# A change to a kernel

A Trainium2 kernel in raw Bass for eight cores. Each change is traced through the code before it is run; then its result is given, and at the end why.

## The reference

~~~python
import jax, jax.numpy as jnp
from jax import lax
import numpy as np
D_MODEL = 1024
BATCH = 16
SEQ = 2048
DEPTH = 2
N_MIXERS = 2
N_HGRN_LAYERS = (DEPTH + N_MIXERS - 1) // N_MIXERS
N_CONV_LAYERS = DEPTH // N_MIXERS
MEM_LEN = 256
HGRN_HEADS = 8
HGRN_DIM = D_MODEL // HGRN_HEADS
HGRN_CHUNK = 64
CONV_WIDTH = 31
XATTN_HEADS = 4
XATTN_DIM = D_MODEL // XATTN_HEADS
D_FF = 2816
RMS_EPS = 1e-6
LN_EPS = 1e-5
kernel_name = "hgrn2_conformer_conv_interleaved_macaron_memxattn"
def rms_norm(x, g):
    xf = x.astype(jnp.float32)
    y = xf * lax.rsqrt(jnp.mean(xf * xf, axis=-1, keepdims=True) + RMS_EPS)
    return (y * g.astype(jnp.float32)).astype(x.dtype)
def layer_norm(x, g, b):
    xf = x.astype(jnp.float32)
    mu = jnp.mean(xf, axis=-1, keepdims=True)
    var = jnp.mean(jnp.square(xf - mu), axis=-1, keepdims=True)
    y = (xf - mu) * lax.rsqrt(var + LN_EPS)
    return (y * g.astype(jnp.float32) + b.astype(jnp.float32)).astype(x.dtype)
def swiglu_ffn(h, w_in, w_out):
    gate, up = jnp.split(h @ w_in, 2, axis=-1)
    return (jax.nn.silu(gate) * up) @ w_out
def hgrn2_mixer(h, w_in, head_norm, w_out, lb):
    B, S, D = h.shape
    n_chunks = S // HGRN_CHUNK
    f32 = jnp.float32
    q, f, i, g = jnp.split(h @ w_in, 4, axis=-1)
    q = jax.nn.silu(q.astype(f32))
    ff = f.astype(f32)
    lbf = lb.astype(f32)
    log_forget = jnp.log(lbf + (1.0 - lbf) * jax.nn.sigmoid(ff))
    k = (1.0 - lbf) * jax.nn.sigmoid(-ff)
    v = i.astype(f32)
    def to_chunks(t):
        return t.reshape(B, n_chunks, HGRN_CHUNK, HGRN_HEADS, HGRN_DIM).transpose(1, 0, 3, 2, 4)
    causal = jnp.tril(jnp.ones((HGRN_CHUNK, HGRN_CHUNK), dtype=bool))
    def chunk_step(state, inp):
        qb, kb, vb, gb = inp
        G = jnp.cumsum(gb, axis=2)
        o_inter = jnp.einsum('bhtk,bhkv->bhtv', qb * jnp.exp(G), state)
        diff = G[:, :, :, None, :] - G[:, :, None, :, :]
        decay = jnp.exp(jnp.where(causal[None, None, :, :, None], diff, -jnp.inf))
        scores = jnp.einsum('bhtk,bhsk,bhtsk->bhts', qb, kb, decay)
        o_intra = jnp.einsum('bhts,bhsv->bhtv', scores, vb)
        G_last = G[:, :, -1:, :]
        k_dec = kb * jnp.exp(G_last - G)
        new_state = state * jnp.exp(G_last[:, :, 0, :, None]) + jnp.einsum('bhsk,bhsv->bhkv', k_dec, vb)
        return new_state, o_inter + o_intra
    state0 = jnp.zeros((B, HGRN_HEADS, HGRN_DIM, HGRN_DIM), f32)
    _, o = lax.scan(chunk_step, state0, (to_chunks(q), to_chunks(k), to_chunks(v), to_chunks(log_forget)))
    o = o.transpose(1, 0, 3, 2, 4).reshape(B, S, HGRN_HEADS, HGRN_DIM).astype(h.dtype)
    o = rms_norm(o, head_norm.reshape(HGRN_HEADS, HGRN_DIM)).reshape(B, S, D)
    o = o * jax.nn.silu(g)
    return o @ w_out
def conformer_conv_mixer(h, w_in, b_in, dw, dw_b, ln_g, ln_b, w_out, b_out):
    D = h.shape[-1]
    a, gate = jnp.split(h @ w_in + b_in, 2, axis=-1)
    u = a * jax.nn.sigmoid(gate)
    u = lax.conv_general_dilated(
        u, dw.astype(u.dtype)[:, None, :], window_strides=(1,),
        padding=[(CONV_WIDTH - 1, 0)],
        dimension_numbers=('NWC', 'WIO', 'NWC'), feature_group_count=D) + dw_b
    u = jax.nn.silu(layer_norm(u, ln_g, ln_b))
    return u @ w_out + b_out
def memory_cross_attention(h, mem_n, wq, wkv, wo):
    B, S, D = h.shape
    q = (h @ wq).reshape(B, S, XATTN_HEADS, XATTN_DIM)
    k, v = jnp.split(mem_n @ wkv, 2, axis=-1)
    k = k.reshape(B, MEM_LEN, XATTN_HEADS, XATTN_DIM)
    v = v.reshape(B, MEM_LEN, XATTN_HEADS, XATTN_DIM)
    s = jnp.einsum('bshd,bmhd->bhsm', q, k).astype(jnp.float32) * (XATTN_DIM ** -0.5)
    p = jax.nn.softmax(s, axis=-1).astype(v.dtype)
    o = jnp.einsum('bhsm,bmhd->bshd', p, v).reshape(B, S, D)
    return o @ wo
def setup_inputs(seed: int = 0) -> dict:
    key = jax.random.key(seed)
    ks = iter(jax.random.split(key, 40))
    D, F, L = D_MODEL, D_FF, DEPTH
    nA, nB = N_HGRN_LAYERS, N_CONV_LAYERS
    def w(shape, fan_in):
        return jax.random.normal(next(ks), shape, jnp.float32) * (fan_in ** -0.5)
    def gain(shape):
        return 1.0 + 0.02 * jax.random.normal(next(ks), shape, jnp.float32)
    def bias(shape):
        return 0.02 * jax.random.normal(next(ks), shape, jnp.float32)
    return {
        "x": jax.random.normal(next(ks), (BATCH, SEQ, D), jnp.float32),
        "mem": jax.random.normal(next(ks), (BATCH, MEM_LEN, D), jnp.float32),
        "ffn1_norm": gain((L, D)),
        "ffn1_w_in": w((L, D, 2 * F), D),
        "ffn1_w_out": w((L, F, D), F),
        "mix_norm": gain((L, D)),
        "hgrn_w_in": w((nA, D, 4 * D), D),
        "hgrn_head_norm": gain((nA, D)),
        "hgrn_w_out": w((nA, D, D), D),
        "hgrn_lb_logits": 0.1 * jax.random.normal(next(ks), (nA + 1, D), jnp.float32),
        "conv_w_in": w((nB, D, 2 * D), D),
        "conv_b_in": bias((nB, 2 * D)),
        "conv_dw": w((nB, CONV_WIDTH, D), CONV_WIDTH),
        "conv_dw_b": bias((nB, D)),
        "conv_ln_g": gain((nB, D)),
        "conv_ln_b": bias((nB, D)),
        "conv_w_out": w((nB, D, D), D),
        "conv_b_out": bias((nB, D)),
        "xattn_norm": gain((L, D)),
        "xattn_wq": w((L, D, D), D),
        "xattn_wkv": w((L, D, 2 * D), D),
        "xattn_wo": w((L, D, D), D),
        "ffn2_norm": gain((L, D)),
        "ffn2_w_in": w((L, D, 2 * F), D),
        "ffn2_w_out": w((L, F, D), F),
        "mem_norm": gain((D,)),
        "final_norm": gain((D,)),
    }
def reference(x, mem, ffn1_norm, ffn1_w_in, ffn1_w_out, mix_norm,
              hgrn_w_in, hgrn_head_norm, hgrn_w_out, hgrn_lb_logits,
              conv_w_in, conv_b_in, conv_dw, conv_dw_b, conv_ln_g, conv_ln_b, conv_w_out, conv_b_out,
              xattn_norm, xattn_wq, xattn_wkv, xattn_wo,
              ffn2_norm, ffn2_w_in, ffn2_w_out, mem_norm, final_norm):
    mem_n = rms_norm(mem, mem_norm)
    lower_bounds = jnp.cumsum(jax.nn.softmax(hgrn_lb_logits.astype(jnp.float32), axis=0), axis=0)
    h = x
    for layer in range(DEPTH):
        h = h + 0.5 * swiglu_ffn(rms_norm(h, ffn1_norm[layer]), ffn1_w_in[layer], ffn1_w_out[layer])
        hn = rms_norm(h, mix_norm[layer])
        j = layer // N_MIXERS
        if layer % N_MIXERS == 0:
            mixed = hgrn2_mixer(hn, hgrn_w_in[j], hgrn_head_norm[j], hgrn_w_out[j], lower_bounds[j])
        else:
            mixed = conformer_conv_mixer(hn, conv_w_in[j], conv_b_in[j], conv_dw[j], conv_dw_b[j],
                                         conv_ln_g[j], conv_ln_b[j], conv_w_out[j], conv_b_out[j])
        h = h + mixed.astype(h.dtype)
        h = h + memory_cross_attention(rms_norm(h, xattn_norm[layer]), mem_n,
                                       xattn_wq[layer], xattn_wkv[layer], xattn_wo[layer])
        h = h + 0.5 * swiglu_ffn(rms_norm(h, ffn2_norm[layer]), ffn2_w_in[layer], ffn2_w_out[layer])
    return rms_norm(h, final_norm)
~~~

## The kernel

This version passes the check below. Parts that the changes do not touch are left out, as marked.

~~~python
import numpy as np
import concourse.bass as bass
import concourse.mybir as mybir
from concourse.bass_utils import run_bass_kernel_spmd
F32 = mybir.dt.float32
BF16 = mybir.dt.bfloat16
AF = mybir.ActivationFunctionType
ALU = mybir.AluOpType
D = 1024
KC = 8
FF = 2816
FC = 22
# ... lines 13 to 16 left out
RMS_EPS = 1e-6
# ... lines 18 to 38 left out
    def matmul(self, out, lhsT, rhs, start, stop):
        k = 4.0 if rhs.dtype == F32 else 1.0
        self._set(max(60.0, k * cols(rhs) * 0.4167 + 4), 230.0)
    def transpose(self, out, in_, identity):
        k = 4.0 if in_.dtype == F32 else 1.0
        self._set(max(60.0, k * in_.shape[0] * 0.4167 + 8), 230.0)
    def activation(self, out, in_, func, bias=0.0, scale=1.0, accum_out=None):
        p = sum(0.0 if type(a) in (int, float) else 93.0 for a in (bias, scale))
        q = 0.0 if accum_out is None else 190.0
        self._set(90 + p + q + 0.833 * cols(in_), 180.0, TABLES.get(func, 0))
    def _dve(self, n, rate, fixed=160.0):
        self._set(fixed + n * rate, 90.0)
    def tensor_tensor(self, out, in0, in1, op):
        self._dve(cols(out), 0.52 if narrow(out, in0, in1) else 1.04)
    def scalar_tensor_tensor(self, out, in0, scalar, in1, op0, op1):
        self._dve(cols(out), 1.04, 120.0 if cols(out) <= 128 else 160.0)
    def tensor_scalar(self, out, in0, scalar1, scalar2, op0, op1=None):
        two = 0.5 if onchip(out, in0) else 1.0
        self._dve(cols(out), 1.04 * two * (0.5 if narrow(out, in0) else 1.0))
    def tensor_copy(self, out, in_):
        two = 0.5 if onchip(out, in_) else 1.0
        self._dve(cols(out), 1.04 * two * (0.5 if narrow(out, in_) else 1.0))
    def reciprocal(self, out, in_):
        self._dve(cols(out), 6.25)
    def tensor_tensor_scan(self, out, data0, data1, initial, op0, op1):
        self._dve(cols(out), 2.12)
    def tensor_reduce(self, out, in_, op, axis):
        self._dve(cols(in_), 1.04)
    def memset(self, ap, value):
        self._dve(cols(ap), 0.52)
    def affine_select(self, out, in_, pattern, compare_op, fill, base, channel_multiplier):
        self._dve(cols(out), 1.04)
    def dma_start(self, out, in_, allow_slow_non_contiguous=False):
        n = out.shape[0] * cols(out)
        self._set(60.0, 2000.0 + n * 4 / 230.0)
# ... lines 74 to 106 left out
class Prog:
# ... lines 108 to 125 left out
    def op(self, eng, fn, reads=(), writes=(), dma=False):
        idx = len(self.ops)
        deps = set()
        for k in reads:
            w = self.last_w.get(k)
            if w is not None:
                deps.add(w)
        for k in writes:
            w = self.last_w.get(k)
            if w is not None:
                deps.add(w)
            deps.update(self.readers.get(k, ()))
        for k in reads:
            self.readers.setdefault(k, []).append(idx)
        for k in writes:
            self.last_w[k] = idx
            self.readers[k] = []
        deps.discard(idx)
        m = self.meter
        fn(m)
        busy, late = m.busy, m.late
        if dma and eng == "pool":
            busy = 900.0
        elif eng == "pool":
            busy *= 2.0
        self.ops.append(dict(eng=eng, fn=fn, deps=deps, dma=dma, signal=False, busy=busy, late=late, table=m.table))
        return idx
# ... lines 153 to 156 left out
        after = [[] for _ in range(n)]
# ... lines 158 to 160 left out
        at = [0.0] * n
# ... lines 162 to 217 left out
    def emit(self, sems, dma_sems):
# ... lines 219 to 228 left out
        half = len(dma_sems) // 2
        slot_rr = {"sp": 0, "pool": 0}
        for e in ENGS:
            for o in per_eng[e]:
                if o["dma"]:
# ... lines 234 to 237 left out
                    o["sem"] = ("dma", s)
# ... lines 239 to 243 left out
        def semobj(s):
            return dma_sems[s[1]] if s[0] == "dma" else sems[s[1]]
# ... lines 246 to 277 left out
class ABuf:
# ... lines 279 to 289 left out
    def keys(self, lo=0, hi=None):
        hi = self.n if hi is None else hi
        b0 = self.off + lo * self.esz
        b1 = self.off + hi * self.esz
        return [("pg", i) for i in range(b0 // PG, (b1 - 1) // PG + 1)]
# ... lines 295 to 302 left out
    def take(self, n, dtype):
        esz = 4 if dtype == F32 else 2
        nb = (n * esz + PG - 1) // PG * PG
        assert self.off + nb <= self.nbytes, ("arena overflow", self.off, nb, self.nbytes)
        b = ABuf(self.arena, self.off, n, dtype)
        self.off += nb
        return b
def build(T=2048, NSEQ=2, stages=None, dump=None):
    NT = T // 128
    NB = T // 512
    ALL = ["ffn1_0", "mix_0", "xattn_0", "ffn2_0", "ffn1_1", "mix_1", "xattn_1", "ffn2_1", "final"]
    stages = ALL if stages is None else stages
    nc = bass.Bass("TRN2", target_bir_lowering=False)
    def din(name, shape):
        return nc.dram_tensor(name, list(shape), F32, kind="ExternalInput").ap()
# ... lines 318 to 325 left out
    hg_wout_d = din("hgrn_w_out", [1, D, D])
# ... lines 327 to 334 left out
    cv_bout_d = din("conv_b_out", [1, D])
    xa_norm_d = din("xattn_norm", [2, D])
    xa_wq_d = din("xattn_wq", [2, D, D])
    xa_wkv_d = din("xattn_wkv", [2, D, 2 * D])
    xa_wo_d = din("xattn_wo", [2, D, D])
    mem_norm_d = din("mem_norm", [D])
    fin_norm_d = din("final_norm", [D])
# ... lines 342 to 348 stand in the diff
        def sb(name, shape, dt):
            return es.enter_context(nc.sbuf_tensor(name, list(shape), dt))
        h = sb("h", [128, NT, D], F32)
# ... lines 352 to 358 stand in the diff
        onesf = sb("onesf", [128, 128], F32)
        maskT = sb("maskT", [128, 128], BF16)
        rmask = sb("rmask", [128, 512], F32)
        stat = sb("stat", [128, 3, 32], F32)
# ... lines 363 to 371 stand in the diff
        block = es.enter_context(nc.Block())
        P = Prog()
        CV = Carver(arena, ARENA_B)
        CV.base = HNT_B
        hnT_buf = ABuf(arena, 0, KC * T, BF16)
        hnT = hnT_buf.ap.rearrange("p (c t) -> p c t", t=T)
        memt_buf = ABuf(arena, ARENA_B - 8192, 2 * D, F32)
# ... lines 379 to 385 stand in the diff
            return ps[:, b, :]
        def psb16(b):
            return ps[:, b, :].bitcast(BF16)
        for blk in range(NB):
            P.op("sp", lambda e, blk=blk: e.dma_start(out=h[:, blk * 4:(blk + 1) * 4, :], in_=x_d[0, blk * 512:(blk + 1) * 512, :].rearrange("(t p) d -> p t d", p=128)),
                 writes=[("h", blk * 4 + i) for i in range(4)], dma=True)
        P.op("pool", lambda e: e.memset(identf[:], 0.0), writes=["identf"])
        P.op("pool", lambda e: e.affine_select(out=identf[:], in_=identf[:], pattern=[[-1, 128]], compare_op=ALU.not_equal, fill=1.0, base=0, channel_multiplier=1), reads=["identf"], writes=["identf"])
        P.op("pool", lambda e: e.tensor_copy(out=ident[:], in_=identf[:]), reads=["identf"], writes=["ident"])
        P.op("pool", lambda e: e.memset(onesf[:], 1.0), writes=["onesf"])
        P.op("pool", lambda e: e.tensor_copy(out=ones[:], in_=onesf[:]), reads=["onesf"], writes=["ones"])
        P.op("pool", lambda e: e.affine_select(out=onesf[:], in_=onesf[:], pattern=[[1, 128]], compare_op=ALU.is_ge, fill=0.0, base=0, channel_multiplier=-1), reads=["onesf"], writes=["onesf"])
# ... lines 398 to 405 stand in the diff
        load_vec(V_L1, hg_lb_d[1])
        load_vec(V_HN, hg_hn_d[0])
        load_vec(V_BA, cv_bin_d[0, 0:D])
        load_vec(V_BG, cv_bin_d[0, D:2 * D])
        load_vec(V_DWB, cv_dwb_d[0])
        load_vec(V_LNG, cv_lng_d[0])
        load_vec(V_LNB, cv_lnb_d[0])
# ... lines 413 to 419 stand in the diff
            P.op("pe", lambda e, c=c: e.transpose(out=ps[:, b0, c * 32:c * 32 + CW], in_=dwtok[:, c * 128:(c + 1) * 128], identity=identf[0:CW, 0:CW]), reads=dwtok_buf.keys() + ["identf"], writes=psk(b0))
        P.op("dve", lambda e: e.tensor_copy(out=dwT[:], in_=ps[:, b0, 0:256].rearrange("p (c j) -> p c j", j=32)[:, :, 0:CW]), reads=psk(b0), writes=["dwT"])
        def load_gain(slot, src):
# ... lines 423 to 430 stand in the diff
        def begin_norm(gain_src):
            g = gslot[0] % 2
            gslot[0] += 1
            load_gain(g, gain_src)
            return g
        def block_rstd(blk):
# ... lines 437 to 439 left out
            P.op("act", lambda e: e.activation(out=stat[:, 1, c0:c0 + 4], in_=stat[:, 0, c0:c0 + 4], func=AF.Sqrt, bias=RMS_EPS, scale=1.0 / D), reads=[("ss", c) for c in range(c0, c0 + 4)], writes=[("sd", blk)])
            P.op("dve", lambda e: e.reciprocal(out=stat[:, 2, c0:c0 + 4], in_=stat[:, 1, c0:c0 + 4]), reads=[("sd", blk)], writes=[("rstd", blk)])
        def norm_block(blk, g, skip_rstd=False):
            if not skip_rstd:
                block_rstd(blk)
            for tt in range(blk * 4, blk * 4 + 4):
                s = tt % 2
                P.op("dve", lambda e, tt=tt, s=s: e.scalar_tensor_tensor(out=hn_tok[:, s, :], in0=h[:, tt, :], scalar=stat[:, 2, tt:tt + 1], in1=gB[:, g, :], op0=ALU.mult, op1=ALU.mult),
                     reads=[("h", tt), ("rstd", blk), ("gB", g)], writes=[("hn_tok", s)])
                b = P.bank()
                for c in range(KC):
                    P.op("pe", lambda e, c=c, s=s, b=b: e.transpose(out=psb16(b)[:, c * 128:(c + 1) * 128], in_=hn_tok[:, s, c * 128:(c + 1) * 128], identity=ident[:]),
                         reads=[("hn_tok", s), "ident"], writes=psk(b))
                eng = "act" if tt % 2 == 0 else "dve"
                if eng == "act":
                    fn = lambda e, tt=tt, b=b: e.activation(out=hnT[:, :, tt * 128:(tt + 1) * 128], in_=psb16(b).rearrange("p (c t) -> p c t", t=128), func=AF.Copy)
                else:
                    fn = lambda e, tt=tt, b=b: e.tensor_copy(out=hnT[:, :, tt * 128:(tt + 1) * 128], in_=psb16(b).rearrange("p (c t) -> p c t", t=128))
                P.op(eng, fn, reads=psk(b), writes=[k for c in range(KC) for k in hnT_buf.keys(c * T + tt * 128, c * T + (tt + 1) * 128)])
        fin_stage = [ABuf(arena, ARENA_B - 16384 + i * 4096, D, F32) for i in range(2)]
        fin_i = [0]
        def final_block(blk, g, sq_i):
            block_rstd(blk)
            for tt in range(blk * 4, blk * 4 + 4):
                fs = fin_stage[fin_i[0] % 2]
                fin_i[0] += 1
                P.op("dve", lambda e, tt=tt, fs=fs: e.scalar_tensor_tensor(out=fs.ap, in0=h[:, tt, :], scalar=stat[:, 2, tt:tt + 1], in1=gB[:, g, :], op0=ALU.mult, op1=ALU.mult),
                     reads=[("h", tt), ("rstd", blk), ("gB", g)], writes=fs.keys())
                P.op("sp", lambda e, tt=tt, fs=fs: e.dma_start(out=y_d[sq_i, tt * 128:(tt + 1) * 128, :], in_=fs.ap), reads=fs.keys(), writes=[("y", sq_i, tt)], dma=True)
# ... lines 469 to 473 left out
        def wload(dst_ap, src_ap, wkeys):
            P.op("pool", lambda e: e.dma_start(out=dst_ap, in_=src_ap), writes=wkeys, dma=True)
        def add_to_h(tt, half, b):
            P.op("dve", lambda e: e.tensor_tensor(out=h[:, tt, half * 512:(half + 1) * 512], in0=psb(b), in1=h[:, tt, half * 512:(half + 1) * 512], op=ALU.add),
                 reads=psk(b) + [("h", tt)], writes=[("h", tt)])
        def emit_ffn(which, layer, hook):
# ... lines 480 to 482 left out
            NS = 3
            wi = [CV.take(KC * 512, BF16) for _ in range(NS)]
            wo = [CV.take(2 * D, BF16) for _ in range(NS)]
# ... lines 486 to 513 left out
            def outproj(g, blk, a):
# ... lines 515 to 517 left out
                for t4 in range(4):
                    tt = blk * 4 + t4
                    for half in range(2):
                        bo = P.bank()
# ... lines 522 to 540 left out
        def emit_xattn(layer, hook):
# ... lines 542 to 546 left out
            wo = CV.take(KC * D, BF16)
# ... lines 548 to 647 left out
        def emit_conv(hook):
# ... lines 649 to 727 left out
            def normalize_chunk(c):
                n = c % 2
                P.op("dve", lambda e: e.tensor_tensor(out=nrm[n].ap, in0=u2v[:, c, :], in1=meanB.ap, op=ALU.subtract), reads=u2.keys(c * 512, (c + 1) * 512) + meanB.keys(), writes=nrm[n].keys())
                P.op("dve", lambda e: e.tensor_tensor(out=nrm[n].ap, in0=nrm[n].ap, in1=rstdB.ap, op=ALU.mult), reads=nrm[n].keys() + rstdB.keys(), writes=nrm[n].keys())
                P.op("dve", lambda e: e.tensor_scalar(out=nrm[n].ap, in0=nrm[n].ap, scalar1=vecs[:, V_LNG, c:c + 1], scalar2=vecs[:, V_LNB, c:c + 1], op0=ALU.mult, op1=ALU.add),
                     reads=nrm[n].keys() + [("vec", V_LNG), ("vec", V_LNB)], writes=nrm[n].keys())
                P.op("act", lambda e: e.activation(out=yTv[:, c, :], in_=nrm[n].ap, func=AF.Silu), reads=nrm[n].keys(), writes=yT.keys(c * 512, (c + 1) * 512))
            for blk in range(NB):
                bs = P.bank(pin=True)
                bq = P.bank(pin=True)
                pend_stats = [None]
                for c in range(KC):
                    d, dgv = next_dg[0]
                    if not (blk == NB - 1 and c == KC - 1):
# ... lines 742 to 748 left out
                    if pend_out[0] is not None:
                        normalize_chunk(c)
                    P.op("dve", lambda e, b=b, c=c: e.tensor_scalar(out=u2v[:, c, :], in0=psb(b), scalar1=vecs[:, V_DWB, c:c + 1], scalar2=None, op0=ALU.add), reads=psk(b) + [("vec", V_DWB)], writes=u2.keys(c * 512, (c + 1) * 512))
                    P.op("act", lambda e, c=c, d=d: e.activation(out=u2b[d].ap, in_=u2v[:, c, :], func=AF.Copy), reads=u2.keys(c * 512, (c + 1) * 512), writes=u2b[d].keys())
                    P.op("act", lambda e, c=c, d=d: e.activation(out=sq[d].ap, in_=u2v[:, c, :], func=AF.Square), reads=u2.keys(c * 512, (c + 1) * 512), writes=sq[d].keys())
                    if pend_out[0] is not None and c == KC - 1:
                        conv_outproj(pend_out[0])
                        pend_out[0] = None
                    def stats_mm(bs=bs, bq=bq, c=c, d=d):
                        P.op("pe", lambda e: e.matmul(psb(bs), lhsT=ones[:], rhs=u2b[d].ap, start=(c == 0), stop=(c == KC - 1)), reads=u2b[d].keys() + ["ones"], writes=psk(bs))
                        P.op("pe", lambda e: e.matmul(psb(bq), lhsT=ones[:], rhs=sq[d].ap, start=(c == 0), stop=(c == KC - 1)), reads=sq[d].keys() + ["ones"], writes=psk(bq))
                    if pend_stats[0] is not None:
# ... lines 761 to 763 left out
                P.op("act", lambda e, bs=bs: e.activation(out=meanB.ap, in_=psb(bs), func=AF.Copy, scale=1.0 / D), reads=psk(bs), writes=meanB.keys())
                P.op("dve", lambda e: e.tensor_tensor(out=tmpB.ap, in0=meanB.ap, in1=meanB.ap, op=ALU.mult), reads=meanB.keys(), writes=tmpB.keys())
                P.op("dve", lambda e, bq=bq: e.scalar_tensor_tensor(out=tmpB.ap, in0=psb(bq), scalar=1.0 / D, in1=tmpB.ap, op0=ALU.mult, op1=ALU.subtract), reads=psk(bq) + tmpB.keys(), writes=tmpB.keys())
                P.unpin(bs)
                P.unpin(bq)
                P.op("act", lambda e: e.activation(out=tmpB.ap, in_=tmpB.ap, func=AF.Sqrt, bias=LN_EPS), reads=tmpB.keys(), writes=tmpB.keys())
                P.op("dve", lambda e: e.reciprocal(out=rstdB.ap, in_=tmpB.ap), reads=tmpB.keys(), writes=rstdB.keys())
                pend_out[0] = blk
            if hasattr(hook, "pre"):
                for blk in range(NB - 1):
                    hook.pre(blk)
            for c in range(KC):
                normalize_chunk(c)
            conv_outproj(pend_out[0])
            if hasattr(hook, "pre"):
                hook.pre(NB - 1)
            for blk in range(NB):
# ... lines 781 to 961 stand in the diff
                gslot[0] += 1
                load_gain(g, mem_norm_d)
                P.op("sp", lambda e, sq_i=sq_i: e.dma_start(out=memt[:], in_=mem_d[sq_i].rearrange("(t p) d -> p t d", p=128)), writes=memt_buf.keys(), dma=True)
                for mt in range(2):
                    norm_stats(memt[:, mt, :], 16 + mt, memt_buf.keys())
                P.op("act", lambda e: e.activation(out=stat[:, 1, 16:18], in_=stat[:, 0, 16:18], func=AF.Sqrt, bias=RMS_EPS, scale=1.0 / D), reads=[("ss", 16), ("ss", 17)], writes=[("sd", "m")])
                P.op("dve", lambda e: e.reciprocal(out=stat[:, 2, 16:18], in_=stat[:, 1, 16:18]), reads=[("sd", "m")], writes=[("rstd", "m")])
                for mt in range(2):
                    s = mt % 2
                    P.op("dve", lambda e, mt=mt, s=s, g=g: e.scalar_tensor_tensor(out=hn_tok[:, s, :], in0=memt[:, mt, :], scalar=stat[:, 2, 16 + mt:17 + mt], in1=gB[:, g, :], op0=ALU.mult, op1=ALU.mult),
                         reads=memt_buf.keys() + [("rstd", "m"), ("gB", g)], writes=[("hn_tok", s)])
                    b = P.bank()
                    for c in range(KC):
                        P.op("pe", lambda e, c=c, s=s, b=b: e.transpose(out=psb16(b)[:, c * 128:(c + 1) * 128], in_=hn_tok[:, s, c * 128:(c + 1) * 128], identity=ident[:]),
                             reads=[("hn_tok", s), "ident"], writes=psk(b))
                    P.op("dve", lambda e, mt=mt, b=b: e.tensor_copy(out=memnT[:, :, mt * 128:(mt + 1) * 128], in_=psb16(b).rearrange("p (c t) -> p c t", t=128)), reads=psk(b), writes=["memnT"])
# ... lines 978 to 988 left out
            def store_block(blk, sq_i=sq_i):
                for tt in range(blk * 4, blk * 4 + 4):
                    P.op("sp", lambda e, tt=tt: e.dma_start(out=y_d[sq_i, tt * 128:(tt + 1) * 128, :], in_=h[:, tt, :]), reads=[("h", tt)], writes=[("y", sq_i, tt)], dma=True)
            def load_x_block(sq, blk):
                P.op("sp", lambda e: e.dma_start(out=h[:, blk * 4:(blk + 1) * 4, :], in_=x_d[sq, blk * 512:(blk + 1) * 512, :].rearrange("(t p) d -> p t d", p=128)),
                     writes=[("h", blk * 4 + i) for i in range(4)], dma=True)
# ... lines 995 to 1005 left out
            if not seq_stages:
                hk = tail_hook_factory()
                for blk in range(NB):
# ... lines 1009 to 1047 left out
def kernel(**inputs):
    arrs = {k: np.ascontiguousarray(np.asarray(inputs[k], dtype=np.float32)) for k in _IN_NAMES}
    B, T, _ = arrs["x"].shape
# ... lines 1051 to 1060 left out
~~~

## The check

Each version is built for the chip and then run in the instruction-level simulator with its race detector on. The run must end, and the outputs must be finite and agree with the reference within bounds. A version can fail by a data race, a semaphore race, a deadlock, NaN or inf, wrong values, a read of memory that it has not written, or a refusal by the build. The simulator fills memory that was never written with NaN and refuses most reads of bytes that still belong to an earlier tile. The race detector takes semaphore waits and drains, with what follows from them, as order. Queue order serves between TensorE's matmuls and transposes, except in the row-tile case below; on another engine it does not order a compute instruction's write after an earlier compute instruction's read, whatever the distance. It also counts as data races, when nothing orders them, two engines on one PSUM bank and 32-partition quadrant, reads included; two matmuls from different row tiles of one tiling mode into one bank and quadrant; and two Pool instructions in which different Q7 cores both read or both write the same 16 partitions, the cores being counted from each operand's start partition. A wait on an engine's compute instruction covers its earlier compute instructions. Most reads of SBUF or PSUM bytes last written under another tensor's name are refused, padding included.

## Change 1, to the kernel above

~~~diff
--- before.py
+++ after.py
@@ -342,7 +342,7 @@
     y_d = nc.dram_tensor("y", [NSEQ, T, D], F32, kind="ExternalOutput").ap()
     dbg_d = nc.dram_tensor("dbg", [128, 8, 512], F32, kind="ExternalOutput").ap() if dump is not None else None
     HNT_B = KC * T * 2
-    ARENA_B = HNT_B + 84 * 1024
+    ARENA_B = HNT_B + 87 * 1024
     from contextlib import ExitStack
     es = ExitStack()
     with es:
@@ -352,7 +352,7 @@
         arena = sb("arena", [128, ARENA_B // 4], F32)
         gB = sb("gB", [128, 2, D], F32)
         hn_tok = sb("hn_tok", [128, 2, D], BF16)
-        junk = sb("junk", [128, 2, D], BF16)
+        junk = sb("junk", [128, D], BF16)
         ident = sb("ident", [128, 128], BF16)
         identf = sb("identf", [128, 128], F32)
         ones = sb("ones", [128, 128], BF16)
@@ -363,9 +363,7 @@
         vecs = sb("vecs", [128, 16, 8], F32)
         dwT = sb("dwT", [128, KC, CW], F32)
         memnT = sb("memnT", [128, KC, MEM], BF16)
-        stf = sb("stf", [128, 128], F32)
-        stb = sb("stb", [128, 128], BF16)
-        sttmp = sb("sttmp", [128, 128], F32)
+        eg = sb("eg", [128, 3, 4], F32)
         ps = es.enter_context(nc.psum_tensor("ps", [128, 8, 512], F32))
         sems = {e: es.enter_context(nc.semaphore("s_" + e)) for e in ENGS}
         dma_sems = [es.enter_context(nc.semaphore("dq%d" % i)) for i in range(24)]
@@ -379,7 +377,7 @@
         memt = memt_buf.ap.rearrange("p (t d) -> p t d", d=D)
         dwtok_buf = ABuf(arena, ARENA_B - 8192 - 4096, D, F32)
         dwtok = dwtok_buf.ap[0:CW, :]
-        V_LB, V_OML, V_NOML, V_HN, V_BA, V_BG, V_DWB, V_LNG, V_LNB, V_L0, V_L1 = range(11)
+        V_LB, V_OML, V_NOML, V_HN, V_BA, V_BG, V_DWB, V_LNG, V_LNB, V_L0, V_L1, V_BT, V_NH, V_LC = range(14)
         def psk(b):
             return [("ps", b)]
         def psb(b):
@@ -398,8 +396,6 @@
         P.op("pool", lambda e: e.tensor_copy(out=maskT[:], in_=onesf[:]), reads=["onesf"], writes=["maskT"])
         P.op("pool", lambda e: e.memset(rmask[:], 1.0), writes=["rmask"])
         P.op("pool", lambda e: e.memset(rmask[:].rearrange("p (c t) -> p c t", t=128)[:, :, 0:1], 0.0), reads=["rmask"], writes=["rmask"])
-        P.op("pool", lambda e: e.memset(stf[:], 0.0), writes=["stf"])
-        P.op("pool", lambda e: e.memset(stb[:], 0.0), writes=["stb"])
         def load_vec(slot, src):
             P.op("sp", lambda e: e.dma_start(out=vecs[:, slot, :], in_=src.rearrange("(c p) -> p c", p=128), allow_slow_non_contiguous=True), writes=[("vec", slot)], dma=True)
         load_vec(V_L0, hg_lb_d[0])
@@ -413,7 +409,9 @@
         P.op("dve", lambda e: e.tensor_tensor(out=vecs[:, V_LB, :], in0=vecs[:, V_L0, :], in1=vecs[:, V_L1, :], op=ALU.subtract), reads=[("vec", V_L0), ("vec", V_L1)], writes=[("vec", V_LB)])
         P.op("act", lambda e: e.activation(out=vecs[:, V_LB, :], in_=vecs[:, V_LB, :], func=AF.Sigmoid), reads=[("vec", V_LB)], writes=[("vec", V_LB)])
         P.op("dve", lambda e: e.tensor_scalar(out=vecs[:, V_OML, :], in0=vecs[:, V_LB, :], scalar1=-1.0, scalar2=1.0, op0=ALU.mult, op1=ALU.add), reads=[("vec", V_LB)], writes=[("vec", V_OML)])
-        P.op("dve", lambda e: e.tensor_scalar(out=vecs[:, V_NOML, :], in0=vecs[:, V_LB, :], scalar1=1.0, scalar2=-1.0, op0=ALU.mult, op1=ALU.add), reads=[("vec", V_LB)], writes=[("vec", V_NOML)])
+        P.op("dve", lambda e: e.tensor_scalar(out=vecs[:, V_NH, :], in0=vecs[:, V_OML, :], scalar1=-0.5, scalar2=None, op0=ALU.mult), reads=[("vec", V_OML)], writes=[("vec", V_NH)])
+        P.op("dve", lambda e: e.tensor_tensor(out=vecs[:, V_BT, :], in0=vecs[:, V_LB, :], in1=vecs[:, V_NH, :], op=ALU.subtract), reads=[("vec", V_LB), ("vec", V_NH)], writes=[("vec", V_BT)])
+        P.op("act", lambda e: e.activation(out=vecs[:, V_LC, :], in_=vecs[:, V_OML, :], func=AF.Ln, scale=0.5), reads=[("vec", V_OML)], writes=[("vec", V_LC)])
         P.op("sp", lambda e: e.dma_start(out=dwtok[:], in_=cv_dw_d[0]), writes=dwtok_buf.keys(), dma=True)
         b0 = P.bank()
         for c in range(KC):
@@ -423,8 +421,7 @@
             P.op("sp", lambda e: e.dma_start(out=gB[:, slot, :], in_=src.partition_broadcast(128)), writes=[("gB", slot)], dma=True)
         gslot = [0]
         def norm_stats(src_tile_ap, col, rkeys):
-            js = col % 2
-            P.op("act", lambda e: e.activation(out=junk[:, js, :], in_=src_tile_ap, func=AF.Square, accum_out=stat[:, 0, col:col + 1]), reads=rkeys, writes=[("ss", col), ("junk", js)])
+            P.op("act", lambda e: e.activation(out=junk[:], in_=src_tile_ap, func=AF.Square, accum_out=stat[:, 0, col:col + 1]), reads=rkeys, writes=[("ss", col), "junk"])
         def norm_rstd(n):
             P.op("act", lambda e: e.activation(out=stat[:, 1, 0:n], in_=stat[:, 0, 0:n], func=AF.Sqrt, bias=RMS_EPS, scale=1.0 / D), reads=[("ss", c) for c in range(n)], writes=["sd"])
             P.op("dve", lambda e: e.reciprocal(out=stat[:, 2, 0:n], in_=stat[:, 1, 0:n]), reads=["sd"], writes=["rstd"])
@@ -781,181 +778,165 @@
                 hook(blk)
         def emit_hgrn(hook):
             CV.reset()
+            GH = 4
+            NWO = 5
             wi = [CV.take(KC * 512, BF16) for _ in range(2)]
-            wo = [CV.take(D, BF16) for _ in range(3)]
-            NSL = 2
-            SQ = [CV.take(512, F32) for _ in range(NSL)]
-            SG = [CV.take(512, F32) for _ in range(NSL)]
-            A = [CV.take(512, F32) for _ in range(NSL)]
-            Bf = [CV.take(512, F32) for _ in range(NSL)]
-            Cf = [CV.take(512, F32) for _ in range(NSL)]
-            qs = [CV.take(512, BF16) for _ in range(NSL)]
-            gs = [CV.take(512, BF16) for _ in range(NSL)]
-            qg = [CV.take(512, BF16) for _ in range(NSL)]
-            kg = [CV.take(512, BF16) for _ in range(NSL)]
-            vt = [CV.take(512, BF16) for _ in range(NSL)]
-            scT = [CV.take(512, BF16) for _ in range(NSL)]
-            kgt = [CV.take(512, BF16) for _ in range(NSL)]
-            dSe = [CV.take(512, F32) for _ in range(NSL)]
-            stF = [CV.take(512, F32) for _ in range(NSL)]
-            stB = [CV.take(512, BF16) for _ in range(NSL)]
+            wo = [CV.take(D, BF16) for _ in range(NWO)]
+            ogT = [[CV.take(512, BF16) for _ in range(NB)] for _ in range(GH)]
+            SQ = [CV.take(512, F32) for _ in range(2)]
+            A = [CV.take(512, F32) for _ in range(2)]
+            Bf = [CV.take(512, F32) for _ in range(2)]
+            Cf = [CV.take(512, F32) for _ in range(2)]
+            gs = [CV.take(512, BF16) for _ in range(3)]
+            qg = [CV.take(512, BF16) for _ in range(3)]
+            vt = [CV.take(512, BF16) for _ in range(3)]
+            kg = [CV.take(512, BF16) for _ in range(2)]
+            kgt = [CV.take(512, BF16) for _ in range(2)]
+            scT = [CV.take(512, BF16) for _ in range(2)]
+            U = [CV.take(512, F32) for _ in range(2)]
+            Sb = [CV.take(512, BF16) for _ in range(2)]
             sqo = [CV.take(512, BF16) for _ in range(2)]
-            rsB = [CV.take(512, F32) for _ in range(2)]
-            og = [CV.take(512, F32) for _ in range(2)]
-            ogT = [CV.take(512, BF16) for _ in range(2)]
+            rs = [CV.take(512, F32) for _ in range(2)]
             def load_head(hd):
                 s = hd % 2
                 v = wi[s].ap.rearrange("p (a k n) -> p a k n", a=4, n=128)
-                for a in range(4):
+                for a in (1, 0, 3, 2):
                     wload(v[:, a], hg_win_d[0][:, a * D + hd * 128:a * D + (hd + 1) * 128].rearrange("(k p) n -> p k n", p=128), wi[s].keys(a * KC * 128, (a + 1) * KC * 128))
-                wload(wo[hd % 3].ap, hg_wout_d[0][hd * 128:(hd + 1) * 128, :], wo[hd % 3].keys())
-            def proj(hd, blk, u):
+            def load_out(hd):
+                wload(wo[hd % NWO].ap, hg_wout_d[0][hd * 128:(hd + 1) * 128, :], wo[hd % NWO].keys())
+            def quad(buf):
+                return buf.ap.rearrange("p (t n) -> p t n", n=128)
+            def proj(i):
+                hd, blk = units[i]
                 s = hd % 2
+                t, u = i % 2, i % 3
                 v = wi[s].ap.rearrange("p (a k n) -> p a k n", a=4, n=128)
-                lbc = vecs[:, V_LB, hd:hd + 1]
-                omlc = vecs[:, V_OML, hd:hd + 1]
-                nomlc = vecs[:, V_NOML, hd:hd + 1]
                 def grp(a):
                     bb = P.bank()
                     for k in range(KC):
-                        P.op("pe", lambda e, bb=bb, a=a, k=k: e.matmul(psb(bb), lhsT=v[:, a, k, :], rhs=hnT[:, k, blk * 512:(blk + 1) * 512], start=(k == 0), stop=(k == KC - 1)),
+                        P.op("pe", lambda e, k=k: e.matmul(psb(bb), lhsT=v[:, a, k, :], rhs=hnT[:, k, blk * 512:(blk + 1) * 512], start=(k == 0), stop=(k == KC - 1)),
                              reads=wi[s].keys(a * KC * 128, (a + 1) * KC * 128) + hnT_keys(blk), writes=psk(bb))
                     return bb
                 bf = grp(1)
+                P.op("act", lambda e: e.activation(out=A[t].ap, in_=psb(bf), func=AF.Tanh, scale=-0.5), reads=psk(bf), writes=A[t].keys())
+                yield
                 bq = grp(0)
+                P.op("act", lambda e: e.activation(out=SQ[t].ap, in_=psb(bq), func=AF.Silu), reads=psk(bq), writes=SQ[t].keys())
                 bgt = grp(3)
-                P.op("act", lambda e: e.activation(out=A[u].ap, in_=psb(bf), func=AF.Sigmoid), reads=psk(bf), writes=A[u].keys())
-                P.op("act", lambda e: e.activation(out=SQ[u].ap, in_=psb(bq), func=AF.Sigmoid), reads=psk(bq), writes=SQ[u].keys())
-                P.op("act", lambda e: e.activation(out=SG[u].ap, in_=psb(bgt), func=AF.Sigmoid), reads=psk(bgt), writes=SG[u].keys())
-                P.op("act", lambda e: e.activation(out=Bf[u].ap, in_=A[u].ap, func=AF.Ln, scale=omlc, bias=lbc), reads=A[u].keys() + [("vec", V_LB), ("vec", V_OML)], writes=Bf[u].keys())
-                P.op("dve", lambda e: e.tensor_tensor(out=SQ[u].ap, in0=psb(bq), in1=SQ[u].ap, op=ALU.mult), reads=psk(bq) + SQ[u].keys(), writes=SQ[u].keys())
-                P.op("dve", lambda e: e.tensor_tensor(out=gs[u].ap, in0=psb(bgt), in1=SG[u].ap, op=ALU.mult), reads=psk(bgt) + SG[u].keys(), writes=gs[u].keys())
-                P.op("pool", lambda e: e.tensor_scalar(out=A[u].ap, in0=A[u].ap, scalar1=nomlc, scalar2=omlc, op0=ALU.mult, op1=ALU.add), reads=A[u].keys() + [("vec", V_NOML), ("vec", V_OML)], writes=A[u].keys())
-                P.op("dve", lambda e: e.tensor_tensor_scan(out=Cf[u].ap, data0=rmask[:], data1=Bf[u].ap, initial=0.0, op0=ALU.mult, op1=ALU.add), reads=Bf[u].keys() + ["rmask"], writes=Cf[u].keys())
-                P.op("act", lambda e: e.activation(out=Bf[u].ap, in_=Cf[u].ap, func=AF.Exp), reads=Cf[u].keys(), writes=Bf[u].keys())
-                P.op("act", lambda e: e.activation(out=Cf[u].ap, in_=Cf[u].ap, func=AF.Exp, scale=-1.0), reads=Cf[u].keys(), writes=Cf[u].keys())
-                P.op("pool", lambda e: e.tensor_tensor(out=qg[u].ap, in0=SQ[u].ap, in1=Bf[u].ap, op=ALU.mult), reads=SQ[u].keys() + Bf[u].keys(), writes=qg[u].keys())
-                P.op("pool", lambda e: e.tensor_tensor(out=kg[u].ap, in0=A[u].ap, in1=Cf[u].ap, op=ALU.mult), reads=A[u].keys() + Cf[u].keys(), writes=kg[u].keys())
+                P.op("act", lambda e: e.activation(out=gs[u].ap, in_=psb(bgt), func=AF.Silu), reads=psk(bgt), writes=gs[u].keys())
+                P.op("act", lambda e: e.activation(out=Bf[t].ap, in_=A[t].ap, func=AF.Ln, scale=vecs[:, V_NH, hd:hd + 1], bias=vecs[:, V_BT, hd:hd + 1]), reads=A[t].keys() + [("vec", V_NH), ("vec", V_BT)], writes=Bf[t].keys())
+                P.op("dve", lambda e: e.tensor_tensor_scan(out=Cf[t].ap, data0=rmask[:], data1=Bf[t].ap, initial=0.0, op0=ALU.mult, op1=ALU.add), reads=Bf[t].keys() + ["rmask"], writes=Cf[t].keys())
+                P.op("act", lambda e: e.activation(out=Bf[t].ap, in_=Cf[t].ap, func=AF.Exp), reads=Cf[t].keys(), writes=Bf[t].keys())
+                P.op("act", lambda e: e.activation(out=Cf[t].ap, in_=Cf[t].ap, func=AF.Exp, scale=-1.0, bias=vecs[:, V_LC, hd:hd + 1]), reads=Cf[t].keys() + [("vec", V_LC)], writes=Cf[t].keys())
+                P.op("dve", lambda e: e.scalar_tensor_tensor(out=kg[t].ap, in0=A[t].ap, scalar=1.0, in1=Cf[t].ap, op0=ALU.add, op1=ALU.mult), reads=A[t].keys() + Cf[t].keys(), writes=kg[t].keys())
+                P.op("pool", lambda e: e.tensor_tensor(out=qg[u].ap, in0=SQ[t].ap, in1=Bf[t].ap, op=ALU.mult), reads=SQ[t].keys() + Bf[t].keys(), writes=qg[u].keys())
+                P.op("pool", lambda e: e.tensor_copy(out=eg[:, u, :], in_=quad(Bf[t])[:, :, 127]), reads=Bf[t].keys(), writes=[("eg", u)])
                 yield
                 bv = P.bank()
                 for t4 in range(4):
                     for k in range(KC):
                         P.op("pe", lambda e, t4=t4, k=k: e.matmul(ps[:, bv, t4 * 128:(t4 + 1) * 128], lhsT=hnT[:, k, blk * 512 + t4 * 128:blk * 512 + (t4 + 1) * 128], rhs=v[:, 2, k, :], start=(k == 0), stop=(k == KC - 1)),
                              reads=wi[s].keys(2 * KC * 128, 3 * KC * 128) + hnT_keys(blk), writes=psk(bv))
-                P.op("dve", lambda e: e.tensor_copy(out=vt[u].ap, in_=psb(bv)), reads=psk(bv), writes=vt[u].keys())
-                if dump is not None and hd == dump[0] and blk == dump[1]:
-                    for di_, bufd in enumerate((A[u], Bf[u], Cf[u], qg[u], kg[u], vt[u], gs[u])):
-                        P.op("pool", lambda e, di_=di_, bufd=bufd: e.dma_start(out=dbg_d[:, di_, :], in_=bufd.ap), reads=bufd.keys(), writes=[("dbg", di_)], dma=True)
+                P.op("act", lambda e: e.activation(out=vt[u].ap, in_=psb(bv), func=AF.Copy), reads=psk(bv), writes=vt[u].keys())
                 yield
-            ri = [0]
-            def rec(hd, blk, u):
-                s = hd % 2
-                vtv = vt[u].ap.rearrange("p (t n) -> p t n", n=128)
-                scTv = scT[u].ap.rearrange("p (t n) -> p t n", n=128)
-                dSev = dSe[u].ap.rearrange("p (t n) -> p t n", n=128)
-                stFv = stF[u].ap.rearrange("p (t n) -> p t n", n=128)
-                stBv = stB[u].ap.rearrange("p (t n) -> p t n", n=128)
-                if blk == 0:
-                    carry_f, carry_b, carry_k = stf[:], stb[:], ["stf", "stb"]
-                else:
-                    pf = stF[1 - u].ap.rearrange("p (t n) -> p t n", n=128)
-                    pb = stB[1 - u].ap.rearrange("p (t n) -> p t n", n=128)
-                    carry_f, carry_b, carry_k = pf[:, 3, :], pb[:, 3, :], stF[1 - u].keys() + stB[1 - u].keys()
+            def rec(i):
+                hd, blk = units[i]
+                t, u = i % 2, i % 3
+                pt, pu = (i - 1) % 2, (i - 1) % 3
+                vtv, scTv, kgtv, Uv, Sbv = quad(vt[u]), quad(scT[t]), quad(kgt[t]), quad(U[t]), quad(Sb[t])
                 bsc = P.bank()
                 for c in range(4):
                     cs = slice(c * 128, (c + 1) * 128)
-                    P.op("pe", lambda e, cs=cs: e.matmul(ps[:, bsc, cs], lhsT=kg[u].ap[:, cs], rhs=qg[u].ap[:, cs], start=True, stop=True), reads=kg[u].keys() + qg[u].keys(), writes=psk(bsc))
+                    P.op("pe", lambda e, cs=cs: e.matmul(ps[:, bsc, cs], lhsT=kg[t].ap[:, cs], rhs=qg[u].ap[:, cs], start=True, stop=True), reads=kg[t].keys() + qg[u].keys(), writes=psk(bsc))
                 bkt = P.bank()
                 for c in range(4):
                     cs = slice(c * 128, (c + 1) * 128)
-                    P.op("pe", lambda e, cs=cs: e.transpose(out=psb16(bkt)[:, cs], in_=kg[u].ap[:, cs], identity=ident[:]), reads=kg[u].keys() + ["ident"], writes=psk(bkt))
-                P.op("dve", lambda e: e.tensor_tensor(out=scTv, in0=ps[:, bsc, :].rearrange("p (t n) -> p t n", n=128), in1=maskT[:, None, :].to_broadcast([128, 4, 128]), op=ALU.mult), reads=psk(bsc) + ["maskT"], writes=scT[u].keys())
-                P.op("act", lambda e: e.activation(out=kgt[u].ap, in_=psb16(bkt)[:, 0:512], func=AF.Copy), reads=psk(bkt), writes=kgt[u].keys())
+                    P.op("pe", lambda e, cs=cs: e.transpose(out=psb16(bkt)[:, cs], in_=kg[t].ap[:, cs], identity=ident[:]), reads=kg[t].keys() + ["ident"], writes=psk(bkt))
+                P.op("dve", lambda e: e.tensor_copy(out=kgt[t].ap, in_=psb16(bkt)[:, 0:512]), reads=psk(bkt), writes=kgt[t].keys())
+                P.op("dve", lambda e: e.tensor_tensor(out=scTv, in0=ps[:, bsc, :].rearrange("p (t n) -> p t n", n=128), in1=maskT[:, None, :].to_broadcast([128, 4, 128]), op=ALU.mult), reads=psk(bsc) + ["maskT"], writes=scT[t].keys())
                 yield
                 bds = P.bank()
                 for c in range(4):
                     cs = slice(c * 128, (c + 1) * 128)
-                    P.op("pe", lambda e, c=c, cs=cs: e.matmul(ps[:, bds, cs], lhsT=kgt[u].ap[:, cs], rhs=vtv[:, c, :], start=True, stop=True), reads=kgt[u].keys() + vt[u].keys(), writes=psk(bds))
-                egls = [Bf[u].ap[:, c * 128 + 127:c * 128 + 128] for c in range(4)]
+                    P.op("pe", lambda e, c=c, cs=cs: e.matmul(ps[:, bds, cs], lhsT=kgtv[:, c, :], rhs=vtv[:, c, :], start=True, stop=True), reads=kgt[t].keys() + vt[u].keys(), writes=psk(bds))
                 for c in range(4):
                     cs = slice(c * 128, (c + 1) * 128)
-                    P.op("dve", lambda e, c=c, cs=cs: e.tensor_scalar(out=dSev[:, c, :], in0=ps[:, bds, cs], scalar1=egls[c], scalar2=None, op0=ALU.mult), reads=psk(bds) + Bf[u].keys(), writes=dSe[u].keys(c * 128, (c + 1) * 128))
-                for c in range(4):
-                    prev = carry_f if c == 0 else stFv[:, c - 1, :]
-                    pk = carry_k if c == 0 else stF[u].keys((c - 1) * 128, c * 128)
-                    P.op("dve", lambda e, c=c, prev=prev: e.scalar_tensor_tensor(out=stFv[:, c, :], in0=prev, scalar=egls[c], in1=dSev[:, c, :], op0=ALU.mult, op1=ALU.add),
-                         reads=pk + Bf[u].keys() + dSe[u].keys(c * 128, (c + 1) * 128), writes=stF[u].keys(c * 128, (c + 1) * 128))
-                    P.op("dve", lambda e, c=c, prev=prev: e.scalar_tensor_tensor(out=stBv[:, c, :], in0=prev, scalar=egls[c], in1=dSev[:, c, :], op0=ALU.mult, op1=ALU.add),
-                         reads=pk + Bf[u].keys() + dSe[u].keys(c * 128, (c + 1) * 128), writes=stB[u].keys(c * 128, (c + 1) * 128))
+                    if c == 0 and blk == 0:
+                        P.op("dve", lambda e, cs=cs: e.tensor_copy(out=Uv[:, 0, :], in_=ps[:, bds, cs]), reads=psk(bds), writes=U[t].keys(0, 128))
+                        continue
+                    if c == 0:
+                        prev, prevk, sc, sck = quad(U[pt])[:, 3, :], U[pt].keys(384, 512), eg[:, pu, 3:4], ("eg", pu)
+                    else:
+                        prev, prevk, sc, sck = Uv[:, c - 1, :], U[t].keys((c - 1) * 128, c * 128), eg[:, u, c - 1:c], ("eg", u)
+                    P.op("dve", lambda e, c=c, cs=cs, prev=prev, sc=sc: e.scalar_tensor_tensor(out=Uv[:, c, :], in0=prev, scalar=sc, in1=ps[:, bds, cs], op0=ALU.mult, op1=ALU.add),
+                         reads=prevk + [sck] + psk(bds), writes=U[t].keys(c * 128, (c + 1) * 128))
+                P.op("pool", lambda e: e.tensor_tensor(out=Sbv, in0=Uv, in1=eg[:, u, :, None].to_broadcast([128, 4, 128]), op=ALU.mult), reads=U[t].keys() + [("eg", u)], writes=Sb[t].keys())
                 yield
                 bo = P.bank()
                 for c in range(4):
                     cs = slice(c * 128, (c + 1) * 128)
-                    P.op("pe", lambda e, c=c, cs=cs: e.matmul(ps[:, bo, cs], lhsT=vtv[:, c, :], rhs=scTv[:, c, :], start=True, stop=False), reads=vt[u].keys() + scT[u].keys(), writes=psk(bo))
-                    sb_prev = carry_b if c == 0 else stBv[:, c - 1, :]
-                    sk = carry_k if c == 0 else stB[u].keys((c - 1) * 128, c * 128)
-                    P.op("pe", lambda e, cs=cs, sb_prev=sb_prev: e.matmul(ps[:, bo, cs], lhsT=sb_prev, rhs=qg[u].ap[:, cs], start=False, stop=True), reads=sk + qg[u].keys(), writes=psk(bo))
-                o = ri[0] % 2
-                ri[0] += 1
-                P.op("act", lambda e: e.activation(out=sqo[o].ap, in_=psb(bo), func=AF.Square), reads=psk(bo), writes=sqo[o].keys())
+                    first = c == 0 and blk == 0
+                    P.op("pe", lambda e, c=c, cs=cs, first=first: e.matmul(ps[:, bo, cs], lhsT=vtv[:, c, :], rhs=scTv[:, c, :], start=True, stop=first), reads=vt[u].keys() + scT[t].keys(), writes=psk(bo))
+                    if first:
+                        continue
+                    pb, pbk = (quad(Sb[pt])[:, 3, :], Sb[pt].keys(384, 512)) if c == 0 else (Sbv[:, c - 1, :], Sb[t].keys((c - 1) * 128, c * 128))
+                    P.op("pe", lambda e, cs=cs, pb=pb: e.matmul(ps[:, bo, cs], lhsT=pb, rhs=qg[u].ap[:, cs], start=False, stop=True), reads=pbk + qg[u].keys(), writes=psk(bo))
+                P.op("act", lambda e: e.activation(out=sqo[t].ap, in_=psb(bo), func=AF.Square), reads=psk(bo), writes=sqo[t].keys())
+                yield
                 bs = P.bank()
-                P.op("pe", lambda e: e.matmul(psb(bs), lhsT=ones[:], rhs=sqo[o].ap, start=True, stop=True), reads=sqo[o].keys() + ["ones"], writes=psk(bs))
-                P.op("act", lambda e: e.activation(out=rsB[o].ap, in_=psb(bs), func=AF.Ln, bias=RMS_EPS, scale=1.0 / 128), reads=psk(bs), writes=rsB[o].keys())
-                P.op("act", lambda e: e.activation(out=rsB[o].ap, in_=rsB[o].ap, func=AF.Exp, scale=-0.5), reads=rsB[o].keys(), writes=rsB[o].keys())
-                P.op("dve", lambda e: e.tensor_tensor(out=og[o].ap, in0=psb(bo), in1=rsB[o].ap, op=ALU.mult), reads=psk(bo) + rsB[o].keys(), writes=og[o].keys())
-                P.op("dve", lambda e: e.scalar_tensor_tensor(out=ogT[o].ap, in0=og[o].ap, scalar=vecs[:, V_HN, hd:hd + 1], in1=gs[u].ap, op0=ALU.mult, op1=ALU.mult), reads=og[o].keys() + gs[u].keys() + [("vec", V_HN)], writes=ogT[o].keys())
-                rec_o[(hd, blk)] = o
+                P.op("pe", lambda e: e.matmul(psb(bs), lhsT=ones[:], rhs=sqo[t].ap, start=True, stop=True), reads=sqo[t].keys() + ["ones"], writes=psk(bs))
+                P.op("act", lambda e: e.activation(out=rs[t].ap, in_=psb(bs), func=AF.Ln, bias=RMS_EPS, scale=1.0 / 128), reads=psk(bs), writes=rs[t].keys())
+                P.op("act", lambda e: e.activation(out=rs[t].ap, in_=rs[t].ap, func=AF.Exp, scale=-0.5), reads=rs[t].keys(), writes=rs[t].keys())
+                P.op("pool", lambda e: e.tensor_tensor(out=rs[t].ap, in0=rs[t].ap, in1=gs[u].ap, op=ALU.mult), reads=rs[t].keys() + gs[u].keys(), writes=rs[t].keys())
+                dst = ogT[hd % GH][blk]
+                P.op("dve", lambda e: e.scalar_tensor_tensor(out=dst.ap, in0=psb(bo), scalar=vecs[:, V_HN, hd:hd + 1], in1=rs[t].ap, op0=ALU.mult, op1=ALU.mult), reads=psk(bo) + rs[t].keys() + [("vec", V_HN)], writes=dst.keys())
                 yield
-            rec_o = {}
-            def outp(hd, blk):
-                o = rec_o[(hd, blk)]
-                w = wo[hd % 3]
+            def outp(i):
+                hd, blk = units[i]
+                if hd % GH != GH - 1:
+                    return
                 for t4 in range(4):
                     tt = blk * 4 + t4
                     for half in range(2):
                         b = P.bank()
-                        P.op("pe", lambda e, b=b, t4=t4, half=half: e.matmul(psb(b), lhsT=ogT[o].ap[:, t4 * 128:(t4 + 1) * 128], rhs=w.ap[:, half * 512:(half + 1) * 512], start=True, stop=True),
-                             reads=ogT[o].keys() + w.keys(), writes=psk(b))
+                        for j in range(GH):
+                            w, src = wo[(hd - GH + 1 + j) % NWO], ogT[j][blk]
+                            P.op("pe", lambda e, b=b, t4=t4, half=half, j=j, w=w, src=src: e.matmul(psb(b), lhsT=src.ap[:, t4 * 128:(t4 + 1) * 128], rhs=w.ap[:, half * 512:(half + 1) * 512], start=(j == 0), stop=(j == GH - 1)),
+                                 reads=src.keys() + w.keys(), writes=psk(b))
                         add_to_h(tt, half, b)
-                    yield
+                    if t4 % 2:
+                        yield
                 if hd == KC - 1:
                     hook(blk)
-            def interleave(gens):
-                alive = [g for g in gens if g is not None]
-                while alive:
-                    for gen in list(alive):
-                        try:
-                            next(gen)
-                        except StopIteration:
-                            alive.remove(gen)
             units = [(hd, blk) for hd in range(KC) for blk in range(NB)]
+            n = len(units)
             load_head(0)
             def step(gen):
                 if gen is not None:
-                    try:
-                        next(gen)
-                    except StopIteration:
-                        pass
+                    next(gen, None)
             def drain(gen):
                 if gen is not None:
                     for _ in gen:
                         pass
-            n = len(units)
             for i in range(n + 2):
-                gp = proj(units[i][0], units[i][1], i % NSL) if i < n else None
-                gr = rec(units[i - 1][0], units[i - 1][1], (i - 1) % NSL) if 1 <= i <= n else None
-                go = outp(*units[i - 2]) if 2 <= i <= n + 1 else None
+                gp = proj(i) if i < n else None
+                gr = rec(i - 1) if 1 <= i <= n else None
+                go = outp(i - 2) if 2 <= i else None
+                step(gp)
+                step(gr)
+                step(go)
+                step(gp)
                 step(gr)
                 step(gr)
-                step(gp)
-                step(go)
                 step(go)
                 step(gp)
+                drain(gr)
                 drain(go)
-                drain(gr)
                 drain(gp)
                 if i < n and units[i][1] == 0 and units[i][0] + 1 < KC:
                     load_head(units[i][0] + 1)
+                if i < n and units[i][1] == 0:
+                    load_out(units[i][0])
         for sq_i in range(NSEQ):
             if any(st.startswith("xattn") for st in stages):
                 g = gslot[0] % 2
~~~

### Trace

1. Hunks in order.
 - `ARENA_B` grows from 84 to 87 KiB above `HNT_B`.
 - `junk` loses its slot axis.
 - `stf`, `stb`, `sttmp` go and `eg [128,3,4]` F32 comes.
 - Vector slots go from 11 to 14 (`V_BT`, `V_NH`, `V_LC`).
 - The memsets of `stf` and `stb` go.
 - Setup computes `V_NH`, `V_BT`, `V_LC` instead of `V_NOML`.
 - `norm_stats` uses one `junk` key.
 - `emit_hgrn` is rewritten: new slots (mod 2 and mod 3), `ogT[4][NB]`, five `wo` slots, Tanh/Silu gates, unscaled state `U` with `Sb`, output projection once per four heads, new interleave and bank lifetimes.

2. SBUF bytes per partition at T=2048: h 65536, arena 32768+89088=121856, gB 8192, hn_tok 4096, junk 2048, ident/identf/ones/onesf/maskT 256+512+256+512+256=1792, rmask 2048, stat 384, vecs 512, dwT 8·31·4=992 (CW taken as the 31 of the convolution), memnT 4096 (MEM as 256), eg 48. The total is 211600. The Trainium skill gives about 208 KiB usable, 212992. The old total was 211600−3072+2048+1280−48=211808, so the new one is smaller by 208. Padding of eg to 64 changes nothing.

3. Arena takes in `emit_hgrn`:
 - wi 16384; wo 5·2048=10240, sum 26624; ogT 16·1024, sum 43008.
 - SQ, A, Bf, Cf 8·2048, sum 59392; gs, qg, vt 9·1024, sum 68608.
 - kg, kgt, scT 6144, sum 74752; U 4096, sum 78848; Sb 2048, sqo 2048, rs 4096, sum 87040.

 The room is 89088. `PG` is not printed. Had it been 2048, the old takes would have come to 100352 over a room of 86016, and the assert would have fired. A power-of-two page is therefore at most 1024, and no take here is rounded.

4. Vector formulas. `V_NH` = −0.5·oml and `V_BT` = lb+0.5·oml. `A` = tanh(−f/2), so sigmoid(f) = 0.5(1−A) and the Ln argument NH·A+BT = lb+oml·sigmoid(f). `Cf` becomes exp(−G+ln(0.5·oml)), and `kg` = (A+1)·Cf = oml·sigmoid(−f)·exp(−G). This is the reference k. The highest slot is 13, below 16. Each new slot is written with its ("vec", …) key before `proj` reads it.

5. State algebra. bds holds dS_c = (k·exp(−G))ᵀv for the chunk. The state obeys S_c = eg_c·(S_{c−1}+dS_c). `U_c = eg_{c-1}*U_{c-1} + dS_c` gives S_{c−1}+dS_c, and `Sb = U*eg` gives S_c. For c=0 with blk>0 the scalar is `eg[:, pu, 3:4]` and prev is `U[pt]` chunk 3, both of unit i−1, which has the same head. For blk 0, c=0 there is a plain copy and no state matmul, which suits a zero state. Nothing unwritten is read, and `stf`/`stb` lose their printed users. Does U overflow? With lb near 0.5 the log forget averages about −0.3, so 128 steps reach about e^40. Even the all-minimum case is about e^88, within fp32 and bf16 range.

6. Slots. Iteration it runs `proj(it)`, `rec(it-1)`, `outp(it-2)`. For it=5, proj writes eg/qg/gs/vt slot 2 and kg slot 1. rec(4) reads slot 1 of the triples and slot 0 of kg; its eg carry would be slot 0, and it is unused since blk=0. At it=6, proj writes triple slot 0, rec(5) reads slot 2, and the carry reads slot 1 and U[0]. All differ. At it=31 proj writes slot 1, rec(30) reads slot 0 and the carry reads slot 2. Closed.

7. Weights. `load_out(hd)` runs at the end of iteration 4hd, into hd%5. The first outp work is unit 12 at iteration 14, reading wo 0..3, loaded at 0, 4, 8, 12. Unit 15 is read at iteration 17. Head 4 lands in wo[4] at 16 and head 5 in wo[0] at 20, after the last read. The last group reads slots 4,0,1,2, loaded at 16, 20, 24, 28, from iteration 30 on. `load_head(1)` at iteration 0 fills wi[1]. `load_head(2)` at iteration 4 refills wi[0] after proj(3).

8. ogT. `rec` of (hd,blk) writes `ogT[hd % GH][blk]`. outp for head 3 reads ogT[0..3][blk] at iterations 14..17, while head 4 rewrites ogT[0][0] at iteration 17 and ogT[0][3] at 20. outp(12) was done at 14 and outp(15) at 17. In the pairing of j, wo[(hd−3+j)%5] goes with ogT[j], the same head.

9. Bank lifetime. `bo` is now read after a `yield`. Is it overwritten first? Step order: gp (1 bank), gr (2), go (4), gp (2), gr (bds), gr (bo), go (4), gp (bv), drain gr (bs, then the read of bo). After bo come 4+1+1=6 allocations. With eight banks taken in rotation the seventh is still free, so bo survives. `bank` is left out; nothing in the printed mixer pins one. The hook, which takes banks too, runs in `drain(go)`, after `drain(gr)` (two go steps stop at the yields t4=1 and t4=3). All other banks are read before the next yield.

10. Accumulation bits. In bo, each chunk issues start=True and then start=False on the same columns before the next start. By the Trainium skill's PSUM page, a start clears bits of the bank but not data, so finished chunks stay. The WAW chain on psk(bo) keeps that order. The lone first chunk has stop=True. outp runs four matmuls in one bank with start at j=0 only.

11. PSUM reads from two engines. `Prog.op` does not order reader against reader. bf, bq, bgt and bv are read by ScalarE only; bsc, bkt and bds by VectorE only. bo is read by ScalarE Square and VectorE stt. The stt needs rs, made by Pool from Exp from Ln, which needs the ones matmul, which reads sqo, which Square wrote. The chain orders the two reads.

12. Legality. Pool operands (SQ, Bf, qg, eg, U, Sb, rs, gs) are all SBUF. VectorE instructions have at most one PSUM tensor input each. Everything starts at partition 0, so no quadrant or Q7 mismatch arises. PSUM writes come from TensorE only. `eg[:, u, :, None].to_broadcast` gives [128,4,128] against the shape of `Uv`. Tanh and Silu are ScalarE functions.

13. Keys and closures. Every eg access carries ("eg", slot). U and Sb carry page keys, which can only widen dependencies. `eg` copy to `Sb` multiply is Pool after Pool on equal partitions and is a recorded dependency. Lambdas bind c, cs, prev, sc, first, pb, j, w and src, while bb, a, bo, bs and dst are locals assigned once per call. `junk` has one slot and one key, on ScalarE only in `norm_stats`.

14. hnT under the hook. hook(0) fires at iteration 30, after proj(28), the last reader of block 0; hook(1) at 31 follows proj(29). The order is right.

15. Weighing: no fault was found. The riskiest new access is the late read of `psb(bo)` after the yield. It closes because `drain(gr)` stands before `drain(go)` and only six banks are taken in between. What remains is unseen code (`bank`, the scheduler, other users of `junk`). The forecast is a pass.

Verdict before the run: it passes the check (chance of passing: 87 in 100).

### Result

The version passed the check.

## Why change 1 passed

A near version gave wrong values:

~~~text
output 0 (16, 2048, 1024): relative error 1.344e-01 (under 2e-2 is asked for); farthest at (14, 1686, 109): -2.9455344676971436 for -1.0023987293243408
~~~

From that version to this one:

~~~diff
--- before.py
+++ after.py
@@ -803,4 +803,5 @@
                 for a in (1, 0, 3, 2):
                     wload(v[:, a], hg_win_d[0][:, a * D + hd * 128:a * D + (hd + 1) * 128].rearrange("(k p) n -> p k n", p=128), wi[s].keys(a * KC * 128, (a + 1) * KC * 128))
+            def load_out(hd):
                 wload(wo[hd % NWO].ap, hg_wout_d[0][hd * 128:(hd + 1) * 128, :], wo[hd % NWO].keys())
             def quad(buf):
@@ -935,4 +936,6 @@
                 if i < n and units[i][1] == 0 and units[i][0] + 1 < KC:
                     load_head(units[i][0] + 1)
+                if i < n and units[i][1] == 0:
+                    load_out(units[i][0])
         for sq_i in range(NSEQ):
             if any(st.startswith("xattn") for st in stages):
~~~

The place that could most easily break is reuse of the five `wo` slots, because the output projection runs two iterations behind `proj` and only every fourth head. `outp(15)`, head 3 block 3, runs at iteration 17 and reads `wo` slots 0 to 3. Head 5 shares slot 0 through `hd % NWO`. In this version, `load_out(units[i][0])` issues head 5's load at the end of iteration 20, after that read was recorded. Head 4 goes to slot 4 at iteration 16.

The near version kept the `wo` load inside `load_head`, which is called for the next head. At the end of iteration 16 it therefore loaded head 5's weights into `wo[0]`, before `outp(15)` was recorded. `Prog.op` orders by recorded order, so the read correctly waited for the wrong weights: no race, just head 0's rows multiplied by head 5's matrix in block 3 (rows 1536 to 2047). The message fits: finite values, error 1.344e-01, farthest at row 1686, inside that block. The message does not name the buffer; the differing lines and the row do. The rule comes from the code: a slot's refill must be recorded after its last reader.

The late read of `bo` also holds: six banks are taken after it, if allocation rotates over eight.

On a chip. No chip run of this version is shown, and a pass in the simulator leaves that open.

The trace in hindsight. Step 7 decided it: it puts head 5 into `wo[0]` at 20 and the last read at iteration 17, which is the exact spot where the near version fails.

Step 5 is false in "Even the all-minimum case is about e^88, within fp32 and bf16 range". That takes lb as exactly 0.5: 128·ln 2 is 88.7, already at the fp32 limit of about 3.4e38. The logits carry noise, so lb can be lower; at 0.45 the same case is about e^102, an overflow. The pass settles the test's inputs, not that extreme case (not run).

Step 9 rested on `bank`, which is left out, and step 2 took `CW` and `MEM` from the reference. The pass settles that the build had space and shows no fault from `bo` reuse.

To carry over. When a projection is deferred over several heads, list for each weight slot the iteration of its last read and the iteration at which its refill is recorded. Tracked dependencies will faithfully deliver the wrong weights if the refill is recorded first.
